# A change to a kernel

A Trainium2 kernel in raw Bass. Each change is traced through the code before it is run; then its result is given, and at the end why.

## The inputs

From the reference program:

~~~python
D_MODEL = 1024
BATCH = 1
SEQ = 512
DEPTH = 1
GRID_W = 64
CTX_LEN = 256
D_SSM = 1024
SSM_HEAD_DIM = 64
SSM_HEADS = D_SSM // SSM_HEAD_DIM
SSM_GROUPS = 2
SSM_STATE = 128
SSM_CONV = 3
SSD_CHUNK = 128
D_HYENA = 1024
HY_ORDER = 2
HY_SHORT = 3
HY_EMB = 33
HY_BANDS = (HY_EMB - 1) // 2
HY_FILTER_WIDTH = 64
HY_DECAY_TARGET = 1e-2
HY_FAST_DECAY = 0.3
HY_SLOW_DECAY = 1.5
N_EXPERTS = 64
TOP_K = 6
N_EXPERT_GROUPS = 8
TOPK_GROUPS = 4
D_EXPERT = 256
D_SHARED = 256
ROUTED_SCALE = 2.5
EXPERT_BLOCK = 128
NORM_EPS = 1e-6
N_ADA = 6
N_XB = D_SSM + SSM_GROUPS * SSM_STATE
N_XBC = D_SSM + 2 * SSM_GROUPS * SSM_STATE
N_DT = 2 * SSM_HEADS
N_Z = D_SSM
N_HY = (HY_ORDER + 1) * D_HYENA
N_GATE = 2 * D_MODEL
N_IN = N_XBC + N_DT + N_Z + N_HY + N_GATE
IN_SPLITS = (N_XBC, N_XBC + N_DT, N_XBC + N_DT + N_Z, N_XBC + N_DT + N_Z + N_HY)
kernel_name = 'hyena_ssd_moe_prefix_dit_block'
F32 = jnp.float32
~~~

The reference program's inputs, by name, type and shape:

~~~text
x: float32 [1, 512, 1024]
c: float32 [1, 1024]
ctx: float32 [1, 256, 1024]
c_ctx: float32 [1024]
ada_w: float32 [1, 1024, 6144]
ada_b: float32 [1, 6144]
norm1_g: float32 [1, 1024]
norm2_g: float32 [1, 1024]
w_in: float32 [1, 1024, 7712]
ssm_conv_w: float32 [1, 3, 1536]
ssm_conv_b: float32 [1, 1536]
ssm_dt_bias: float32 [1, 2, 16]
ssm_a_log: float32 [1, 2, 16]
ssm_d: float32 [1, 16]
ssm_norm_g: float32 [1, 1024]
w_ssm_out: float32 [1, 1024, 1024]
hy_conv_w: float32 [1, 3, 3072]
hy_conv_b: float32 [1, 3072]
hy_w1: float32 [1, 33, 64]
hy_b1: float32 [1, 64]
hy_w2: float32 [1, 64, 64]
hy_b2: float32 [1, 64]
hy_w3: float32 [1, 64, 64]
hy_b3: float32 [1, 64]
hy_freq: float32 [1, 3, 64]
hy_w_out: float32 [1, 64, 4096]
hy_decay: float32 [1, 2, 1024]
hy_bias: float32 [1, 2, 1024]
w_hy_out: float32 [1, 1024, 1024]
w_o: float32 [1, 1024, 1024]
router_w: float32 [1, 1024, 64]
router_bias: float32 [1, 64]
e_w_gate: float32 [1, 64, 1024, 256]
e_w_up: float32 [1, 64, 1024, 256]
e_w_down: float32 [1, 64, 256, 1024]
sh_w_gate: float32 [1, 1024, 256]
sh_w_up: float32 [1, 1024, 256]
sh_w_down: float32 [1, 256, 1024]
final_g: float32 [1024]
~~~

## The kernel

This version passes the check below. Parts that the changes do not touch are left out, as marked.

~~~python
from contextlib import ExitStack
import concourse.bass as bass
from concourse import mybir
ALU = mybir.AluOpType
ACT = mybir.ActivationFunctionType
AX = mybir.AxisListType
F32 = mybir.dt.float32
I32 = mybir.dt.int32
U32 = mybir.dt.uint32
P = 128
D = 1024
KD = D // P
L = 512
LT_ = L // P
# ... lines 15 to 18 left out
D_XBC = D + 2 * GROUPS * NS
N_HY = 3 * D
EPS = 1e-6
HQ = 256
W_CHUNK = 256
RING = 4
E, TOPK, DE = 64, 6, 256
EG, TOPG = 8, 4
SCALE_R = 2.5
PAIR_STRIDE = 8
PAD_PAIR = L * PAIR_STRIDE
MAX_BLOCKS = E + (L * TOPK - E) // P
# ... lines 31 to 33 left out
TP_HI = 6.28125
TP_LO = TWO_PI - TP_HI
ROUND_MAGIC = 12582912.0
PI_SAFE = 3.1415925
COLS = {}
_at = 0
for _n, _w in (("c", 8), ("c_ctx", 8), ("norm1_g", 8), ("ada_b", 16), ("ssm_norm_g", 8),
               ("ssm_w", 36), ("ssm_b", 12), ("hy_w", 72), ("hy_b", 24), ("neg_t", 4), ("not_t0", 4),
               ("mlp", 6), ("jcol", 1)):
    COLS[_n] = (_at, _at + _w)
    _at += _w
N_COLS = _at
ADA_EARLY = [("ada", j) for j in range(8)]
# ... lines 47 to 66 stand in the diff
for _m in range(12):
    _kind = ("xs", _m) if _m < 8 else ("B", _m - 8) if _m < 10 else ("C", _m - 10)
    SSM_TILES.append((AT_XBC + _m // 2, _m % 2, "ssm", _m, False) + _kind)
    if _m < 10:
        SSM_TILES.append((AT_XBC + _m // 2, _m % 2, "ssm", _m, True) + _kind)
HY_TILES = []
for _i in range(24):
    _part, _m = ("v", _i) if _i < 8 else ("p0", _i - 8) if _i < 16 else ("p1", _i - 16)
    _conv = {"v": 16, "p0": 0, "p1": 8}[_part] + _m
    HY_TILES.append((AT_HY + _i // 2, _i % 2, "hy", _conv, False, _part, _m))
def col(cols, name, i=0, n=1):
    at = COLS[name][0] + i
    return cols[:, at:at + n]
# ... lines 80 to 83 left out
def build(nc, d):
    with ExitStack() as ctx:
# ... lines 86 to 88 left out
        class Region:
            def __init__(self, at):
                self.at = at
            def take(self, *shape, parts=P, dtype=F32):
                n = 1
                for s in shape:
                    n *= s
                v = arena[0:parts, self.at:self.at + n]
                self.at += n
                assert self.at <= arena_len, self.at
                if dtype is not F32:
                    v = v.bitcast(dtype)
                if len(shape) == 1:
                    return v
                names = "abcd"[:len(shape)]
                sizes = {k: s for k, s in zip(names, shape)}
                return v.rearrange(f"p ({' '.join(names)}) -> p {' '.join(names)}", **sizes)
        fixed = Region(0)
# ... lines 107 to 113 left out
        small = fixed.take(64)
        ring_at = fixed.at
# ... lines 116 to 119 left out
        r = Region(phase_at)
        xin = r.take(TA, D)
        junk = r.take(D)
        modrow = r.take(2, W_CHUNK, parts=2)
        r = Region(phase_at)
        xs_tok = r.take(TA, D)
# ... lines 126 to 128 left out
        zs = r.take(LT_, D)
        xdt = r.take(2, 2, D)
        xdte = r.take(D)
        sb_in = r.take(LT_, D)
        sf_in = r.take(D)
# ... lines 134 to 138 left out
        y1 = r.take(D)
        y2 = r.take(D)
# ... lines 141 to 147 left out
        v_ss = small[:, 0:8]
        v_rstd = small[:, 8:16]
        ssd_end = r.at
        r = Region(phase_at)
# ... lines 152 to 155 left out
        v_tok = r.take(LT_, D)
        p0_tok = r.take(LT_, D)
# ... lines 158 to 175 left out
        r = Region(phase_at)
        gates = r.take(2, KD, L)
        mergedT = r.take(KD, L)
        x1 = r.take(LT_, D)
        after_x1 = r.at
        r.take(KD, L)
        rows = r.take(4, D)
        h2 = r.take(LT_, D)
        squares2 = r.take(D)
# ... lines 185 to 189 left out
        pair_ids = r.take(LT_ * TOPK, dtype=I32)
        sg = r.take(2, DE)
        r = Region(ring_at)
        gu_w = r.take(3, KD, 2 * DE)
        down_w = r.take(3, 2, D)
# ... lines 195 to 211 left out
        w_tok = r.take(LT_, TOPK)
# ... lines 213 to 221 left out
        dest_k = r.take(LT_, TOPK)
        dest_i = r.take(LT_ * TOPK, dtype=I32)
# ... lines 224 to 230 left out
        idx_g = r.take(2, 1, dtype=I32)
        idx_s = r.take(2, 1, dtype=I32)
        onehot = r.take(TOPK, E)
        assert r.at <= phase_at + 2 * KD * L, r.at
        r = Region(phase_at + 2 * KD * L)
        shg = r.take(2, L)
        hh = r.take(2, DE)
        hhT = r.take(2, 2, P)
        yo = r.take(2, D)
        assert r.at <= phase_at + 3 * KD * L, r.at
        r = Region(after_x1)
        xg = r.take(2, D)
# ... lines 243 to 249 stand in the diff
        x_out = [h2[:, 1], h2[:, 2], h2[:, 3], rows[:, 0]]
        def sem(name):
            return ctx.enter_context(nc.semaphore(name))
        s_const = sem("constants_loaded")
        s_x = sem("x_loaded")
        s_ring = [sem(f"ring_loaded_{i}") for i in range(RING)]
        s_pe = sem("phases_ended")
        s_silu_c = sem("silu_c_ready")
        s_modmm = sem("mod_rows_summed")
        s_modrow = sem("mod_row_copied")
        s_modtr = sem("mod_rows_turned")
        s_mod = sem("mod_columns_ready")
# ... lines 262 to 329 left out
        s_mp = sem("merge_tile_summed")
        s_gt = sem("gate_ready")
        s_mg = sem("merge_tile_gated")
# ... lines 333 to 364 left out
        s_shx = sem("shared_output_added")
        s_pi = sem("pool_index_ready")
        s_pseen = sem("pool_waits_met")
        s_gu = sem("block_hidden_summed")
        s_sg = sem("block_silu_done")
        s_h = sem("block_hidden_ready")
        s_th = sem("hidden_turned")
        s_hte = sem("hiddenT_copied")
        s_xt = sem("rows_turned")
        s_xea = sem("rowsT_low_copied")
        s_xeb = sem("rowsT_high_copied")
        s_ym = sem("block_output_summed")
# ... lines 377 to 383 stand in the diff
        s_xz = sem("rows_cleared")
        s_gul = [sem(f"gate_up_loaded_{u}") for u in range(2)]
# ... lines 386 to 392 stand in the diff
        h2_dram = nc.dram_tensor("h2_rows", (L, D), F32, kind="Internal").ap()
# ... lines 394 to 402 stand in the diff
        for g, t in enumerate(SSM_TILES):
            freed[t[0]] = (s_proj, g + 1)
        for j in range(4):
            freed[AT_Z + j] = (s_zmm, 4 * (LT_ - 1) + j + 1)
        for g, t in enumerate(HY_TILES):
            freed[t[0]] = (s_proj, len(SSM_TILES) + g + 1)
        for n in range(32):
            freed[merge_item(n)] = (s_mp, n + 1)
        for m in range(16):
            freed[late_item(m)] = (s_part, m + 1)
        tiles = SSM_TILES + HY_TILES
        def ring_wait(eng, item):
            eng.wait_ge(s_ring[item % RING], 16 * (item // RING + 1))
        def phase_end(eng, n):
            eng.sem_inc(s_pe, 1)
            eng.wait_ge(s_pe, 4 * n)
        V = nc.vector
# ... lines 420 to 426 stand in the diff
            return sum(t[5] in ("xs", "B", "v", "p0") for t in tiles[:g])
        def silu_before(g):
            return sum(t[2] == "ssm" for t in tiles[:g])
        def in_ring(t):
            return t[5] in ("xs", "v", "p0") or (t[5] == "B" and t[4])
        def conv_out(g):
            item, c, conv, ct, is_ctx, what, m = tiles[g]
            n = LC if is_ctx else L
            if in_ring(tiles[g]):
                return (acc if conv == "ssm" else acc_hy)[:, sum(map(in_ring, tiles[:g])) % 3, 0:n]
            return {"B": BT, "C": CT, "p1": p1T}[what][:, m, :]
        def project_pe(pe, g, first):
            item, c, conv, ct, is_ctx, what, m = tiles[g]
            n, t0 = (LC, L) if is_ctx else (L, 0)
            ring_wait(pe, item)
            if g >= first + 4:
                pe.wait_ge(s_cv, g - 3)
            for k in range(KD):
                mm = nc.tensor.matmul(bank(g % 4)[:, 0:n], ring[:, item % RING, k, c * P:(c + 1) * P],
# ... lines 446 to 454 left out
        def turn_pe(pe, g, first):
# ... lines 456 to 465 left out
            for i in range(CT_ if t[4] else LT_):
                src = conv_out(g)[:, i * P:(i + 1) * P]
                if t[2] == "hy":
                    src = conv_out(g).rearrange("p (h t a) -> p a h t", a=2, h=2)[:, i // 2, i % 2]
                mm = nc.tensor.transpose(bank(4 + j % 2)[:, i * P:(i + 1) * P], src, ident)
            mm.then_inc(s_tr, 1)
        def conv_act(act, g0, g1, first):
            for g in range(g0, g1):
                item, c, conv, ct, is_ctx, what, m = tiles[g]
# ... lines 475 to 481 left out
                nc.scalar.activation(out, bank(g % 4)[:, 0:out.shape[1]], ACT.Identity,
                                     scale=col(cols, conv + "_w", ctn + ct),
# ... lines 484 to 490 left out
        def turned_act(act, g):
# ... lines 492 to 496 left out
            dst = {"xs": xs_tok, "B": B_tok, "v": v_tok, "p0": p0_tok}[t[5]]
            act.wait_ge(s_tr, j + 1)
            nc.scalar.copy(dst[:, t0:t0 + n, t[6] * P:(t[6] + 1) * P],
                           bank(4 + j % 2)[:, 0:n * P].rearrange("p (t c) -> p t c", c=P)).then_inc(s_te, 1)
        def conv_dve(dve, g0, g1):
            for g in range(g0, g1):
                item, c, conv, ct, is_ctx, what, m = tiles[g]
# ... lines 504 to 512 left out
        def mod_chunk(pe, n, item):
            ring_wait(pe, item)
# ... lines 515 to 518 left out
            for k in range(KD):
                mm = nc.tensor.matmul(bank(n % 2)[0:2, 0:W_CHUNK], silu_c[:, k, :], ring[:, item % RING, k, :],
# ... lines 521 to 559 left out
        def state_dve(dve, link, u):
# ... lines 561 to 563 left out
            src, dst = {0: (None, sf_in), 1: (sf_in, sf_in), 2: (None, sb_in[:, 3]),
# ... lines 565 to 567 left out
            if src is None:
                nc.vector.tensor_copy(heads(dst), new).then_inc(s_stu, 1)
            else:
                link(nc.vector.tensor_tensor(heads(dst), heads(src),
                                             over(ecs[:, c, 64 + 16 * dirn:80 + 16 * dirn], HD), ALU.mult))
                nc.vector.tensor_tensor(heads(dst), new, heads(dst), ALU.add).then_inc(s_stu, 1)
# ... lines 574 to 615 left out
        def gate_squares(act, c):
            act.wait_ge(s_yc, c + 1)
            for g in range(GROUPS):
                if 2 * c + g >= 1:
                    act.wait_ge(s_vss, 2 * c + g)
                nc.scalar.activation(squares, zs[:, c, g * 512:(g + 1) * 512], ACT.Square,
                                     accum_out=v_ss[:, 2 * c + g:2 * c + g + 1]).then_inc(s_vss, 1)
        HY_STEPS = [(q + i, o) for q in range(0, D // HQ, 2) for o in range(2) for i in range(2)]
# ... lines 624 to 632 left out
        def mlp_act(act, layer):
# ... lines 634 to 636 left out
            nc.scalar.activation(sin_arg, bank(6)[0:64, :], ACT.Identity, scale=col(cols, "mlp", 3 + layer)[0:64],
                                 bias=small[0:64, 48 + layer:49 + layer]).then_inc(s_arg, 1)
# ... lines 639 to 647 left out
        def rows_dma(act, s):
            q, o = HY_STEPS[s]
            c0 = o * D + q * HQ
# ... lines 651 to 654 left out
            src = d["hy_w_out"].rearrange("p (a n) -> p a n", a=2)[:, :, c0:c0 + HQ]
            act.dma_start(w_f, src).then_inc(s_rows, 16)
# ... lines 657 to 673 left out
        def filter_act(act, s):
# ... lines 675 to 677 left out
            for a in range(LT_):
                last = nc.scalar.activation(window[:, a, :], decay_row, ACT.Exp, scale=col(cols, "neg_t", a))
            last.then_inc(s_win, 1)
# ... lines 681 to 684 left out
            nc.scalar.activation(h_bwd[:, 0, :], ps[:, b, HQ:], ACT.Identity, scale=col(cols, "not_t0", 0))
# ... lines 686 to 702 left out
        def transform_pe(cos_of, sin_of, done):
            for ft in range(2):
                for par in range(2):
                    for cs, src in enumerate((cos_of, sin_of)):
                        for h in range(2):
                            a = 2 * par + h
                            mm = nc.tensor.matmul(bank(4 + 2 * ft + par)[:, cs * HQ:(cs + 1) * HQ],
                                                  dft_f[:, cs, a, ft * P:(ft + 1) * P], src[:, a, :],
# ... lines 711 to 732 left out
        def mirror_dve(dve, s, copied, dst, done):
            dve.wait_ge(copied, 2 * s + 2)
            even = ps[:, 4:8, :].rearrange("p (f e) n -> p f e n", e=2)[:, :, 0, :]
            nc.vector.tensor_tensor(dst[:, 0], even, odd, ALU.add)
            nc.vector.tensor_tensor(dst[:, 1], even, odd, ALU.subtract).then_inc(done, 1)
# ... lines 738 to 776 left out
        def inverse_dve(dve, s):
            q, o = HY_STEPS[s]
            dve.wait_ge(s_imm, s + 1)
            cs = slice(q * HQ, (q + 1) * HQ)
            if o == 0:
                nc.vector.tensor_tensor(v_tok[:, :, cs], ps[:, 0:4, 0:HQ], p0_tok[:, :, cs], ALU.mult).then_inc(s_iv, 1)
            else:
                for h in range(2):
                    p1 = p1T[:, 2 * q + h, :].rearrange("p (t a) -> p a t", a=2)
                    last = nc.vector.tensor_tensor(p1, bank(h).rearrange("p (a t) -> p a t", a=2), p1, ALU.mult)
                last.then_inc(s_iv, 1)
        def merge_pe(pe, n):
            item, c = merge_item(n), n % 2
            src = hT[:, :, 0:L] if n < 16 else p1T if n < 24 else yT
            ring_wait(pe, item)
            if 4 <= n < 20:
                pe.wait_ge(s_gt, n - 3)
            elif n >= 20:
                pe.wait_ge(s_mg, n - 19)
            for k in range(KD):
                mm = nc.tensor.matmul(bank(4 + n % 4), ring[:, item % RING, k, c * P:(c + 1) * P], src[:, k, :],
                                      start=(k == 0), stop=(k == KD - 1))
            mm.then_inc(s_mp, 1)
        def late_part(dve, link, m):
            item = late_item(m)
            ring_wait(dve, item)
            if m >= 2:
                dve.wait_ge(s_rowmm, m - 1)
            part, w = mod_part[:, m % 2, :], ring[:, item % RING]
            link(V.tensor_scalar(part, w[:, 0, :], silu_c[:, 0, 0:1], None, ALU.mult))
            for k in range(1, KD):
                last = V.scalar_tensor_tensor(part, w[:, k, :], silu_c[:, k, 0:1], part, ALU.mult, ALU.add)
                if k < KD - 1:
                    link(last)
            last.then_inc(s_part, 1)
        def late_spread(pe, m):
            pe.wait_ge(s_part, m + 1)
            if m >= 2:
                pe.wait_ge(s_row, m - 1)
            nc.tensor.matmul(bank(m % 2)[:, 0:W_CHUNK], ones, mod_part[:, m % 2, :], start=True,
                             stop=True).then_inc(s_rowmm, 1)
        def late_row(dve, link, m):
            sec, cs = m // 4, slice((m % 4) * W_CHUNK, (m % 4 + 1) * W_CHUNK)
            row, total = rows[:, sec, cs], bank(m % 2)[:, 0:W_CHUNK]
            dve.wait_ge(s_rowmm, m + 1)
            if m == 0:
                dve.wait_ge(s_rowin, 32)
            if sec == 2:
                link(V.scalar_tensor_tensor(row, total, 1.0, row, ALU.add, ALU.add))
                V.tensor_tensor(row, row, n2_row[:, cs], ALU.mult).then_inc(s_row, 1)
            else:
                V.tensor_tensor(row, total, row, ALU.add).then_inc(s_row, 1)
# ... lines 829 to 851 left out
        def route_dve(dve, link, t):
            dve.wait_ge(s_sc0, t + 1)
            link(V.tensor_tensor(sel[:, t, 0:E], scores[:, t], bias_row, ALU.add))
            for g in range(EG):
                last = V.max(grp8[:, g, :], sel[:, t, g * 8:(g + 1) * 8])
            link(last)
# ... lines 858 to 867 left out
            V.tensor_copy(top_rep[:, 0:TOPK], top8[:, t, 0:TOPK])
# ... lines 869 to 879 left out
            mm.then_inc(s_gu, 1)
        def turn_hidden(pe, u):
            for f in range(2):
                mm = nc.tensor.transpose(bank(2)[:, (2 * u + f) * P:(2 * u + f + 1) * P],
                                         hh[:, u, f * P:(f + 1) * P], ident)
            mm.then_inc(s_th, 1)
        def down(pe, u, half):
            for f in range(2):
                mm = nc.tensor.matmul(bank(5 + half), hhT[:, u, f, :], down_w[:, u, f, half * 512:(half + 1) * 512],
                                      start=(f == 0), stop=(f == 1))
            mm.then_inc(s_ym, 1)
        def rowsT_low(u):
# ... lines 892 to 897 stand in the diff
            for dst, src in ((ident, d["ident"]), (tri_le, d["tri_le"]), (tri_gt, d["tri_gt"]),
                             (tri_ge, d["tri_ge"]), (tri_lt, d["tri_lt"]), (cols[:, 0:N_COLS], d["cols"])):
                sp.dma_start(dst, src).then_inc(s_const, 16)
            for i in range(2):
                item = i
                sp.dma_start(ring[:, item % RING], d["ada"][item]).then_inc(s_ring[item % RING], 16)
            for t in range(TA):
                src = d["x"][t * P:(t + 1) * P, :] if t < LT_ else d["ctx"][(t - LT_) * P:(t - LT_ + 1) * P, :]
                sp.dma_start(xin[:, t], src).then_inc(s_x, 16)
            for item in range(2, N_RING):
                name, chunk = RING_ITEMS[item]
                if item >= RING:
                    sp.wait_ge(*freed[item - RING])
                sp.dma_start(ring[:, item % RING], d[name][chunk]).then_inc(s_ring[item % RING], 16)
                if item == AT_XBC + 1:
                    sp.wait_ge(s_pe, 4)
                    sp.dma_start(w_dt, d["w_dt"]).then_inc(s_w_dt, 16)
                    sp.dma_start(rows_ssd, d["rows_ssd"].partition_broadcast(P)).then_inc(s_w_dt, 16)
                if item == AT_HY + 3:
                    sp.wait_ge(s_pe, 8)
                    sp.dma_start(zpos, d["zpos"]).then_inc(s_hyin, 16)
                    sp.dma_start(hy_w1, d["hy_w1"]).then_inc(s_hyin, 16)
                    sp.dma_start(hy_w23, d["hy_w23"]).then_inc(s_hyin, 16)
                if item == AT_HY + 5:
                    sp.dma_start(dft_f, d["dft_f"]).then_inc(s_dft, 16)
                    sp.dma_start(dft_i, d["dft_i"]).then_inc(s_dft, 16)
                if item == AT_GATE + 6:
# ... lines 925 to 931 stand in the diff
                    sp.dma_start(iota_row, d["iota64"]).then_inc(s_rw, 16)
                    sp.dma_start(pair_ids, d["pair_ids"]).then_inc(s_rw, 16)
            sp.wait_ge(s_mp, 32)
            sp.dma_start(gu_w[:, 2], d["sh_gu"]).then_inc(s_shl, 16)
            sp.dma_start(down_w[:, 2], d["sh_down"]).then_inc(s_shl, 16)
            for t in range(LT_):
                sp.wait_ge(s_h2, t + 1)
                sp.dma_start(h2_dram[t * P:(t + 1) * P, :], h2[:, t]).then_inc(s_h2st, 16)
            sp.wait_ge(s_brow, 2)
            for u in range(2):
                e = nc.sync.value_load(erow[0:1, u:u + 1], min_val=0, max_val=E - 1)
                sp.dma_start(gu_w[:, u], d["w_gu"][bass.ds(e, 1)].rearrange("a p k n -> p (a k) n")).then_inc(s_gul[u], 16)
                sp.dma_start(down_w[:, u], d["w_down"][bass.ds(e, 1)].rearrange("a p k n -> p (a k) n")).then_inc(s_dnl[u], 16)
            steps_n = nc.sync.value_load(nstep[0:1, 0:1], min_val=1, max_val=NPAIR_IT)
            with sp.Fori(1, NPAIR_IT) as i:
                with sp.If(i < steps_n):
                    for u in range(2):
                        e = nc.sync.value_load(erow[0:1, bass.ds(i * 2 + u, 1)], min_val=0, max_val=E - 1)
                        sp.wait_ge(s_gu, i * 2 + u - 1)
                        sp.wait_ge(s_brow, 2)
                        sp.dma_start(gu_w[:, u], d["w_gu"][bass.ds(e, 1)].rearrange("a p k n -> p (a k) n")).then_inc(s_gul[u], 16)
                        sp.wait_ge(s_ym, i * 4 + 2 * u - 2)
                        sp.wait_ge(s_brow, 2)
                        sp.dma_start(down_w[:, u], d["w_down"][bass.ds(e, 1)].rearrange("a p k n -> p (a k) n")).then_inc(s_dnl[u], 16)
            for u in range(2):
# ... lines 957 to 966 stand in the diff
            sp.wait_ge(s_out, 16 * LT_)
        @block.gpsimd
        def _(pool):
            nc.gpsimd.memset(ones[:, :], 1.0).then_inc(s_const, 16)
            pool.wait_ge(s_const, 16 * 7)
            phase_end(pool, 1)
            for u, (dirn, c) in enumerate(STATE_UPDATES[:7]):
                pool_xdte(pool, u, dirn, c)
            for c in range(LT_):
                pool.wait_ge(s_te, SSM_TURNED)
                for dirn in range(2):
                    if c >= 2:
# ... lines 979 to 1005 left out
            for m in range(8):
                pool.wait_ge(s_mg, 8 + m + 1)
                nc.gpsimd.tensor_tensor(mergedT[:, m, :], mergedT[:, m, :], gates[:, 1, m, :], ALU.add).then_inc(s_mga, 1)
# ... lines 1009 to 1015 left out
            for c in range(LT_ * TOPK):
# ... lines 1017 to 1019 left out
            pool.wait_ge(s_scat, 16 * LT_ * TOPK)
# ... lines 1021 to 1034 left out
            with pool.Fori(0, NPAIR_IT) as i:
                with pool.If(i < steps_n):
# ... lines 1037 to 1040 left out
                        nc.gpsimd.tensor_copy(idx_g[:, u], tokens[:, bass.ds(i * 2 + 2 + u, 1)]).then_inc(s_pi, 1)
                        pool.wait_ge(s_pi, i * 4 + u + 3)
                        pool.sem_inc(s_pseen, 1)
                        gather_rows(u, None).then_inc(s_xg[u], 16)
                    for u in range(2):
                        pool.wait_ge(s_sca[u], i * 16)
                        pool.wait_ge(s_slot, 16)
                        nc.gpsimd.tensor_copy(idx_s[:, u], slots[:, bass.ds(i * 2 + u, 1)]).then_inc(s_pi, 1)
                        pool.wait_ge(s_pi, i * 4 + u + 5)
                        pool.wait_ge(s_yea, i * 2 + u + 1)
                        pool.wait_ge(s_yeb, i * 2 + u + 1)
                        pool.sem_inc(s_pseen, 1)
                        nc.gpsimd.indirect_dma_start(
# ... lines 1054 to 1059 stand in the diff
            for j in range(8):
                mod_chunk(pe, j, AT_ADA1 + j)
            for k in range(KD):
                for part, (t0, n) in enumerate(((0, LT_), (LT_, CT_))):
                    g = 2 * k + part
                    if k == 0:
                        pe.wait_ge(s_xn, t0 + n)
                    if g >= 4:
                        pe.wait_ge(s_hT, g - 3)
                    for t in range(n):
                        mm = nc.tensor.transpose(bank(4 + g % 4)[:, t * P:(t + 1) * P],
                                                 xin[:, t0 + t, k * P:(k + 1) * P], ident)
                    mm.then_inc(s_htr, 1)
# ... lines 1073 to 1133 left out
            for g in range(N_SSM, N_SSM + HY_EARLY):
# ... lines 1135 to 1146 left out
            conv_pe(pe, N_SSM, N_SSM + 4, N_SSM, HY_EARLY)
# ... lines 1148 to 1163 left out
                signal_pe(pe, s)
                if s >= 1:
                    inverse_pe(pe, s - 1)
                if s < N_STEPS - 1:
                    spectrum_pe(pe, s + 1)
                if s < N_STEPS - 2:
                    filter_pe(pe, s + 2)
            pe.wait_ge(s_ub, N_STEPS)
            for n in range(2):
                merge_pe(pe, n)
            inverse_pe(pe, N_STEPS - 1)
            for n in range(2, 4):
                merge_pe(pe, n)
# ... lines 1177 to 1185 stand in the diff
                for j in range(4):
                    n = 4 * t + j
                    if t == 0:
                        ring_wait(pe, AT_WO + j)
                    if n >= 4:
                        pe.wait_ge(s_x1, n - 3)
                    for k in range(KD):
                        mm = nc.tensor.matmul(bank(n % 4)[:, 0:W_CHUNK], mergedT[:, k, t * P:(t + 1) * P],
                                              ring[:, (AT_WO + j) % RING, k, :], start=(k == 0), stop=(k == KD - 1))
                    mm.then_inc(s_xmm, 1)
                    if t >= 1 and j == 2:
                        turn_h2(pe, t - 1)
# ... lines 1198 to 1218 left out
            for t in range(LT_):
                for half in range(2):
                    n = 2 * t + half
# ... lines 1222 to 1226 left out
                    for f in range(2):
                        mm = nc.tensor.matmul(bank(6 + half), shg[:, f, t * P:(t + 1) * P],
                                              down_w[:, 2, f, half * 512:(half + 1) * 512], start=(f == 0), stop=(f == 1))
# ... lines 1230 to 1260 left out
        def _(act):
# ... lines 1262 to 1264 left out
            for t in range(TA):
# ... lines 1266 to 1268 left out
                nc.scalar.activation(junk, xin[:, t], ACT.Square,
                                     accum_out=small[:, 16 + t:17 + t]).then_inc(s_ss, 1)
            act.wait_ge(s_rs, 1)
            nc.scalar.activation(small[:, 32:32 + TA], small[:, 24:24 + TA], ACT.Sqrt).then_inc(s_rs, 1)
            mod_rows_act(act, 0, 8)
            act.wait_ge(s_mod, 4)
            for k in range(KD):
                for part, (t0, n) in enumerate(((0, L), (L, LC))):
                    g = 2 * k + part
                    act.wait_ge(s_htr, g + 1)
                    nc.scalar.activation(hT[:, k, t0:t0 + n], bank(4 + g % 4)[:, 0:n], ACT.Identity,
                                         scale=scale1[:, k, part:part + 1],
# ... lines 1281 to 1286 left out
            nc.scalar.activation(dtw[:, 2], dtw[:, 1], ACT.Exp, scale=-1.0).then_inc(s_dta, 1)
# ... lines 1288 to 1312 left out
            nc.scalar.activation(v_rstd, v_rstd, ACT.Sqrt).then_inc(s_vr, 1)
            for m in range(KD):
                act.wait_ge(s_ytr, m + 1)
                nc.scalar.activation(yT[:, m, :], bank(4 + m % 4), ACT.Identity,
                                     scale=col(cols, "ssm_norm_g", m)).then_inc(s_yT, 1)
# ... lines 1318 to 1341 left out
            for n in range(16):
                act.wait_ge(s_mp, n + 1)
                nc.scalar.activation(gates[:, n // 8, n % 8, :], bank(4 + n % 4), ACT.Sigmoid).then_inc(s_gt, 1)
            for t in range(LT_ + 1):
                if t >= 1:
                    h2T_act(act, t - 1)
                if t < LT_:
# ... lines 1349 to 1351 left out
                    nc.scalar.activation(squares2, x1[:, t], ACT.Square,
                                         accum_out=small[:, 16 + t:17 + t]).then_inc(s_ss2, 1)
                    act.wait_ge(s_rs2, 2 * t + 1)
                    nc.scalar.activation(small[:, 32 + t:33 + t], small[:, 24 + t:25 + t],
                                         ACT.Sqrt).then_inc(s_rs2, 1)
# ... lines 1357 to 1362 left out
            rowsT_low(0).then_inc(s_xea, 1)
            act.wait_ge(s_xt, 2)
            rowsT_low(1).then_inc(s_xea, 1)
            steps_n = nc.scalar.value_load(nstep[0:1, 0:1], min_val=1, max_val=NPAIR_IT)
            with act.Fori(0, NPAIR_IT) as i:
                with act.If(i < steps_n):
                    for u in range(2):
                        act.wait_ge(s_gu, i * 2 + u + 1)
                        nc.scalar.activation(sg[:, u, :], bank(u)[:, 0:DE], ACT.Silu).then_inc(s_sg, 1)
                    for u in range(2):
                        act.wait_ge(s_xt, i * 2 + u + 3)
                        rowsT_low(u).then_inc(s_xea, 1)
# ... lines 1375 to 1387 stand in the diff
            def link(ins):
                steps[0] += 1
                ins.then_inc(s_dve, 1)
                dve.wait_ge(s_dve, steps[0])
            dve.wait_ge(s_const, 16 * 7)
            dve.wait_ge(s_ss, TA)
            V.tensor_scalar(small[:, 24:24 + TA], small[:, 16:16 + TA], 1.0 / D, EPS, ALU.mult,
                            ALU.add).then_inc(s_rs, 1)
            dve.wait_ge(s_rs, 2)
            link(V.reciprocal(small[:, 40:40 + TA], small[:, 32:32 + TA]))
            for t in range(TA):
                V.tensor_scalar(xin[:, t], xin[:, t], small[:, 40 + t:41 + t], None, ALU.mult).then_inc(s_xn, 1)
# ... lines 1400 to 1418 left out
            link(V.reciprocal(dtw[:, 1], dtw[:, 3]))
# ... lines 1420 to 1439 left out
            for c in range(LT_):
                for q in range(4):
# ... lines 1442 to 1446 left out
                    if q in (1, 2):
                        dve.wait_ge(s_off, 2 * c + q)
                        dst = y1 if q == 1 else y2
                        V.tensor_tensor(dst.rearrange("p (h e) -> p h e", e=HD),
# ... lines 1451 to 1466 left out
            V.tensor_scalar(v_rstd, v_ss, 1.0 / 512, EPS, ALU.mult, ALU.add).then_inc(s_vr, 1)
            dve.wait_ge(s_vr, 2)
            link(V.reciprocal(v_rstd, v_rstd))
# ... lines 1470 to 1475 left out
            V.tensor_tensor(small[0:64, 48:51], col(cols, "mlp", 0, 3)[0:64], col(cols, "mlp", 3, 3)[0:64],
# ... lines 1477 to 1488 left out
            filter_dve(dve, link, 1)
            conv_dve(dve, N_ALL - 1, N_ALL)
            for s in range(N_STEPS):
                mirror_dve(dve, s, s_uod, u4, s_ub)
                product_dve(dve, s)
                if s >= 1:
                    inverse_dve(dve, s - 1)
                fold_dve(dve, s)
                if s < N_STEPS - 1:
                    mirror_dve(dve, s + 1, s_kod, spec, s_kb)
                if s < N_STEPS - 2:
                    filter_dve(dve, link, s + 2)
# ... lines 1501 to 1519 stand in the diff
            dve.wait_ge(s_mga, 8)
            V.memset(grp[:, 8:16], SENTINEL)
            V.memset(grp_rep, SENTINEL)
            V.memset(top_rep, SENTINEL)
            link(V.memset(sel[:, :, E:E + 8], SENTINEL))
            for t in range(LT_):
                for j in range(4):
                    n = 4 * t + j
                    cs = slice(j * W_CHUNK, (j + 1) * W_CHUNK)
                    dve.wait_ge(s_xmm, n + 1)
                    link(V.tensor_tensor(xmix[:, n % 2, :], bank(n % 4)[:, 0:W_CHUNK], rows[:, 0, cs], ALU.mult))
                    V.tensor_tensor(x1[:, t, cs], x1[:, t, cs], xmix[:, n % 2, :], ALU.add).then_inc(s_x1, 1)
                dve.wait_ge(s_ss2, t + 1)
                V.tensor_scalar(small[:, 24 + t:25 + t], small[:, 16 + t:17 + t], 1.0 / D, EPS, ALU.mult,
                                ALU.add).then_inc(s_rs2, 1)
                dve.wait_ge(s_rs2, 2 * t + 2)
                link(V.reciprocal(small[:, 40 + t:41 + t], small[:, 32 + t:33 + t]))
                link(V.scalar_tensor_tensor(h2[:, t], x1[:, t], small[:, 40 + t:41 + t], rows[:, 2],
                                            ALU.mult, ALU.mult))
                V.tensor_tensor(h2[:, t], h2[:, t], rows[:, 1], ALU.add).then_inc(s_h2, 1)
# ... lines 1540 to 1568 left out
            for t in range(LT_):
                link(V.tensor_tensor(onehot, each(iota_row, TOPK), over(idx_f[:, t, 0:TOPK], E), ALU.is_equal))
                V.tensor_tensor(chosen[:, 0], onehot, each(dest[:, t], TOPK), ALU.mult)
                link(V.tensor_tensor(chosen[:, 1], onehot, each(scores[:, t], TOPK), ALU.mult))
                V.tensor_reduce(dest_k[:, t], chosen[:, 0], AX.X, ALU.add)
                link(V.tensor_reduce(w_tok[:, t], chosen[:, 1], AX.X, ALU.add))
            V.tensor_copy(dest_i, dest_k.rearrange("p t k -> p (t k)")).then_inc(s_dst, 1)
            link(V.tensor_reduce(w_sum, w_tok, AX.X, ALU.add))
            link(V.reciprocal(w_sum, w_sum))
            link(V.scalar_tensor_tensor(w_tok, w_tok, SCALE_R, over(w_sum, TOPK), ALU.mult, ALU.mult))
            dve.wait_ge(s_bt, 1)
            V.tensor_copy(erow, bank(4)[0:1, 0:P]).then_inc(s_brow, 1)
            for t in range(LT_):
                for half in range(2):
                    n = 2 * t + half
                    cs = slice(half * 512, (half + 1) * 512)
                    dve.wait_ge(s_shy, n + 1)
                    link(V.tensor_tensor(acc2[:, 0, cs], bank(6 + half), rows[:, 3, cs], ALU.mult))
                    V.tensor_tensor(x1[:, t, cs], x1[:, t, cs], acc2[:, 0, cs], ALU.add).then_inc(s_shx, 1)
# ... lines 1588 to 1594 left out
            with dve.Fori(0, NPAIR_IT) as i:
                with dve.If(i < steps_n):
                    for u in range(2):
                        dve.wait_ge(s_sg, i * 2 + u + 1)
                        V.tensor_tensor(hh[:, u, :], bank(u)[:, DE:2 * DE], sg[:, u, :], ALU.mult).then_inc(s_h, 1)
                    for u in range(2):
                        dve.wait_ge(s_th, i * 2 + u + 1)
                        V.tensor_copy(hhT[:, u], bank(2)[:, 2 * u * P:(2 * u + 2) * P].rearrange(
                            "p (f n) -> p f n", f=2)).then_inc(s_hte, 1)
                        dve.wait_ge(s_xt, i * 2 + u + 3)
                        rowsT_high(u).then_inc(s_xeb, 1)
                        dve.wait_ge(s_ym, i * 4 + 2 * u + 2)
                        dve.wait_ge(s_sca[u], i * 16)
# ... lines 1608 to 1627 stand in the diff
    from concourse.bass_utils import run_bass_kernel_spmd
    arrays = host_arrays(inputs, np)
    nc = bacc.Bacc("TRN2", target_bir_lowering=False, num_devices=1)
    d = {n: nc.dram_tensor("in_" + n, a.shape, mybir.dt.from_np(a.dtype), kind="ExternalInput").ap()
         for n, a in arrays.items()}
    d["out"] = nc.dram_tensor("out_x", (L, D), F32, kind="ExternalOutput").ap()
    build(nc, d)
    r = run_bass_kernel_spmd(nc, [{"in_" + n: a for n, a in arrays.items()}], core_ids=[0])
    return r.results[0]["out_x"].reshape(1, L, D)
def host_arrays(inputs, np):
    x = {k: np.asarray(v) for k, v in inputs.items()}
    def chunks(w, n):
        k = w.shape[0] // P
# ... lines 1641 to 1644 left out
    w_in = x["w_in"][0]
# ... lines 1646 to 1655 left out
    named = {"c": x["c"], "c_ctx": x["c_ctx"], "norm1_g": x["norm1_g"], "ada_b": x["ada_b"].reshape(-1)[0:2 * D],
# ... lines 1657 to 1668 left out
    out = {
# ... lines 1670 to 1672 left out
        "ada": chunks(x["ada_w"][0], W_CHUNK),
        "w_in": chunks(np.concatenate([w_in[:, 0:n_x], w_in[:, n_x + n_dt:]], axis=1), W_CHUNK),
        "w_dt": chunks(w_in[:, n_x:n_x + n_dt], n_dt)[0],
        "rows_ssd": np.concatenate([x["ssm_dt_bias"].reshape(-1), x["ssm_a_log"].reshape(-1),
                                    x["ssm_d"].reshape(-1)]),
        "ada_b_late": x["ada_b"].reshape(-1)[2 * D:], "norm2_g": x["norm2_g"].reshape(-1),
        "w_hy_out": chunks(x["w_hy_out"][0], W_CHUNK), "w_ssm_out": chunks(x["w_ssm_out"][0], W_CHUNK),
# ... lines 1680 to 1688 left out
        "w_down": np.ascontiguousarray(x["e_w_down"][0].reshape(E, 2, P, D).transpose(0, 2, 1, 3)),
        "sh_gu": np.ascontiguousarray(
            np.stack([x["sh_w_gate"][0], x["sh_w_up"][0]], axis=1).reshape(KD, P, 2 * DE).transpose(1, 0, 2)),
        "sh_down": np.ascontiguousarray(x["sh_w_down"][0].reshape(2, P, D).transpose(1, 0, 2)),
        "pair_ids": ((np.arange(LT_)[None, :, None] * P + np.arange(P)[:, None, None]) * PAIR_STRIDE
                     + np.arange(TOPK)[None, None, :]).reshape(P, LT_ * TOPK).astype(np.int32),
# ... lines 1695 to 1697 left out
~~~

## The check

Each version is built for the chip and then run in the instruction-level simulator with its race detector on. The run must end, and the outputs must be finite and agree with the reference within bounds. A version can fail by a data race, a semaphore race, a deadlock, NaN or inf, wrong values, a read of memory that it has not written, or a refusal by the build. The simulator fills memory that was never written with NaN and refuses most reads of bytes that still belong to an earlier tile.

## Change 1, to the kernel above

~~~diff
--- before.py
+++ after.py
@@ -47,20 +47,17 @@
 XBC_CHUNKS = [("w_in", j) for j in range(6)]
 Z_CHUNKS = [("w_in", j) for j in range(6, 10)]
 HY_CHUNKS = [("w_in", 10 + j) for j in (8, 9, 10, 11, 0, 1, 2, 3, 4, 5, 6, 7)]
-GATE_CHUNKS = [c for j in range(8) for c in (("w_in", 22 + j), ("ada", 8 + 2 * j), ("ada", 9 + 2 * j))]
-HYO_CHUNKS = [("w_hy_out", j) for j in range(4)]
-SSO_CHUNKS = [("w_ssm_out", j) for j in range(4)]
+MERGE_CHUNKS = ([("w_in", 22 + j) for j in range(8)] + [("w_hy_out", j) for j in range(4)]
+                + [("w_ssm_out", j) for j in range(4)])
+MERGE_CHUNKS = [c for j in range(16) for c in (MERGE_CHUNKS[j], ("ada", 8 + j))]
 WO_CHUNKS = [("w_o", j) for j in range(4)]
-RING_ITEMS = (ADA_EARLY + XBC_CHUNKS + Z_CHUNKS + HY_CHUNKS + GATE_CHUNKS + HYO_CHUNKS + SSO_CHUNKS
-              + WO_CHUNKS)
+RING_ITEMS = (ADA_EARLY + XBC_CHUNKS + Z_CHUNKS + HY_CHUNKS + MERGE_CHUNKS + WO_CHUNKS)
 AT_ADA1 = 0
 AT_XBC = AT_ADA1 + 8
 AT_Z = AT_XBC + 6
 AT_HY = AT_Z + 4
 AT_GATE = AT_HY + 12
-AT_HYO = AT_GATE + 24
-AT_SSO = AT_HYO + 4
-AT_WO = AT_SSO + 4
+AT_WO = AT_GATE + 32
 N_RING = AT_WO + 4
 assert N_RING == len(RING_ITEMS)
 SSM_TILES = []
@@ -243,7 +240,7 @@
         xgT = r.take(2, KD, P)
         chosen = xgT[:, 0].rearrange("p k n -> p (k n)")[:, 0:2 * TOPK * E].rearrange(
             "p (a k e) -> p a k e", a=2, k=TOPK)
-        y_in = Region(ring_at).take(2, TOPK, D)
+        y_in = Region(ring_at).take(3, TOPK, D)
         acc2 = Region(phase_at).take(2, D)
         n2_row = h2[:, 0]
         fin_row = h2[:, 0]
@@ -377,7 +374,11 @@
         s_yea = sem("output_low_copied")
         s_yeb = sem("output_high_copied")
         s_fl = sem("final_gain_loaded")
+        s_cw = sem("token_first_share_ready")
         s_cmb = sem("token_sum_ready")
+        s_cg = sem("token_sum_gated")
+        s_cx = sem("final_residual_ready")
+        s_cx3 = sem("last_final_residual_ready")
         s_ss3 = sem("final_squares_summed")
         s_rs3 = sem("final_rstd_step")
         s_fo = sem("output_tile_ready")
@@ -386,7 +387,7 @@
         s_dnl = [sem(f"down_loaded_{u}") for u in range(2)]
         s_xg = [sem(f"rows_gathered_{u}") for u in range(2)]
         s_sca = [sem(f"outputs_scattered_{u}") for u in range(2)]
-        s_yl = [sem(f"token_outputs_loaded_{u}") for u in range(2)]
+        s_yl = [sem(f"token_outputs_loaded_{u}") for u in range(2 * LT_)]
         s_out = sem("stores_done")
         def bank(b):
             return ps[:, b, :]
@@ -394,9 +395,9 @@
         y_dram = nc.dram_tensor("pair_outputs", (L * PAIR_STRIDE, D), F32, kind="Internal").ap()
         slot_dram = nc.dram_tensor("slot_table", (P * NBLK, 1), I32, kind="Internal").ap()
         def merge_item(n):
-            return AT_GATE + 3 * (n // 2) if n < 16 else AT_HYO + (n - 16) // 2
+            return AT_GATE + 2 * (n // 2)
         def late_item(m):
-            return AT_GATE + 3 * (m // 2) + 1 + m % 2
+            return AT_GATE + 2 * m + 1
         freed = {}
         for j in range(8):
             freed[AT_ADA1 + j] = (s_modmm, j + 1)
@@ -420,7 +421,7 @@
         SSM_TURNED = sum(t[5] != "C" for t in SSM_TILES)
         Z_AHEAD = 11
         N_SSM, N_ALL = len(SSM_TILES), len(tiles)
-        HY_EARLY = 3
+        HY_EARLY = 4
         DT_READY = 4
         STATE_UPDATES = [(0, 4), (0, 5), (1, 5), (1, 4), (1, 3), (1, 2), (1, 1), (0, 0), (0, 1), (0, 2)]
         def turned_before(g):
@@ -892,6 +893,26 @@
             return nc.scalar.copy(xgT[:, u, 0:4, :], bank(3).rearrange("p (k n) -> p k n", k=4))
         def rowsT_high(u):
             return nc.vector.tensor_copy(xgT[:, u, 4:8, :], bank(4).rearrange("p (k n) -> p k n", k=4))
+        def final_act(act, t):
+            if t < LT_ - 1:
+                act.wait_ge(s_cx, t + 1)
+            else:
+                act.wait_ge(s_cx3, 1)
+            if t >= 1:
+                act.wait_ge(s_ss3, t)
+            nc.scalar.activation(squares2, x1[:, t], ACT.Square, accum_out=small[:, 16 + t:17 + t]).then_inc(s_ss3, 1)
+            act.wait_ge(s_rs3, 2 * t + 1)
+            nc.scalar.activation(small[:, 32 + t:33 + t], small[:, 24 + t:25 + t], ACT.Sqrt).then_inc(s_rs3, 1)
+        def final_dve(dve, link, t):
+            dve.wait_ge(s_ss3, t + 1)
+            V.tensor_scalar(small[:, 24 + t:25 + t], small[:, 16 + t:17 + t], 1.0 / D, EPS, ALU.mult,
+                            ALU.add).then_inc(s_rs3, 1)
+            dve.wait_ge(s_rs3, 2 * t + 2)
+            link(V.reciprocal(small[:, 40 + t:41 + t], small[:, 32 + t:33 + t]))
+            if t < LT_ - 1:
+                dve.wait_ge(s_cx, t + 1)
+            V.scalar_tensor_tensor(x_out[t], x1[:, t], small[:, 40 + t:41 + t], fin_row, ALU.mult,
+                                   ALU.mult).then_inc(s_fo, 1)
         block = ctx.enter_context(nc.Block())
         @block.sync
         def _(sp):
@@ -925,7 +946,7 @@
                     sp.wait_ge(s_pe, 12)
                     sp.dma_start(rows, d["ada_b_late"].rearrange("(s c) -> s c", s=4).partition_broadcast(P)).then_inc(s_rowin, 16)
                     sp.dma_start(n2_row, d["norm2_g"].partition_broadcast(P)).then_inc(s_rowin, 16)
-                if item == AT_GATE + 14:
+                if item == AT_GATE + 16:
                     sp.dma_start(x1, d["x"].rearrange("(t p) c -> p t c", p=P)).then_inc(s_x1l, 16)
                     sp.dma_start(router_w, d["router_w"]).then_inc(s_rw, 16)
                     sp.dma_start(bias_row, d["router_bias"].partition_broadcast(P)).then_inc(s_rw, 16)
@@ -957,10 +978,12 @@
                 sp.wait_ge(s_sca[u], steps_n * 16)
             sp.dma_start(fin_row, d["final_g"].partition_broadcast(P)).then_inc(s_fl, 16)
             for t in range(LT_):
-                if t >= 2:
-                    sp.wait_ge(s_cmb, t - 1)
-                src = y_dram.rearrange("(t p k) c -> t p k c", p=P, k=PAIR_STRIDE)[t, :, 0:TOPK, :]
-                sp.dma_start(y_in[:, t % 2], src).then_inc(s_yl[t % 2], 16)
+                if t >= 3:
+                    sp.wait_ge(s_cmb, t - 2)
+                for half in range(2):
+                    ks = slice(half * 3, half * 3 + 3)
+                    src = y_dram.rearrange("(t p k) c -> t p k c", p=P, k=PAIR_STRIDE)[t, :, ks, :]
+                    sp.dma_start(y_in[:, t % 3, ks], src).then_inc(s_yl[2 * t + half], 16)
             for t in range(LT_):
                 sp.wait_ge(s_fo, t + 1)
                 sp.dma_start(d["out"][t * P:(t + 1) * P, :], x_out[t]).then_inc(s_out, 16)
@@ -1054,6 +1077,13 @@
                             out=y_dram, out_offset=bass.IndirectOffsetOnAxis(ap=idx_s[:, u], axis=0),
                             in_=yo[:, u], in_offset=None, bounds_check=PAD_PAIR - 1,
                             oob_is_err=False).then_inc(s_sca[u], 16)
+            for t in range(LT_ - 1):
+                pool.wait_ge(s_cmb, t + 1)
+                if t >= 1:
+                    pool.wait_ge(s_cx, t)
+                nc.gpsimd.tensor_tensor(acc2[:, t % 2], acc2[:, t % 2], rows[:, 3], ALU.mult).then_inc(s_cg, 1)
+                pool.wait_ge(s_cg, t + 1)
+                nc.gpsimd.tensor_tensor(x1[:, t], x1[:, t], acc2[:, t % 2], ALU.add).then_inc(s_cx, 1)
         @block.tensor
         def _(pe):
             pe.wait_ge(s_const, 16 * 7)
@@ -1177,9 +1207,10 @@
             phase_end(pe, 3)
             for n in range(4, 32):
                 merge_pe(pe, n)
-                if 5 <= n < 21 and n % 2:
-                    late_spread(pe, n - 5)
-                    late_spread(pe, n - 4)
+                if n >= 5 and n % 2:
+                    late_spread(pe, (n - 5) // 2)
+            for m in range(14, 16):
+                late_spread(pe, m)
             pe.wait_ge(s_mga, 8)
             pe.wait_ge(s_row, 16)
             for t in range(LT_):
@@ -1375,13 +1406,15 @@
                         act.wait_ge(s_ym, i * 4 + 2 * u + 1)
                         act.wait_ge(s_sca[u], i * 16)
                         nc.scalar.copy(yo[:, u, 0:512], bank(5)).then_inc(s_yea, 1)
-            for t in range(LT_):
-                act.wait_ge(s_cmb, t + 1)
+            for t in range(LT_ + 1):
+                if t < LT_:
+                    act.wait_ge(s_yl[2 * t], 16)
+                    if t >= 2:
+                        act.wait_ge(s_cx, t - 1)
+                    nc.scalar.activation(acc2[:, t % 2], y_in[:, t % 3, 0, :], ACT.Identity,
+                                         scale=w_tok[:, t, 0:1]).then_inc(s_cw, 1)
                 if t >= 1:
-                    act.wait_ge(s_ss3, t)
-                nc.scalar.activation(squares2, x1[:, t], ACT.Square, accum_out=small[:, 16 + t:17 + t]).then_inc(s_ss3, 1)
-                act.wait_ge(s_rs3, 2 * t + 1)
-                nc.scalar.activation(small[:, 32 + t:33 + t], small[:, 24 + t:25 + t], ACT.Sqrt).then_inc(s_rs3, 1)
+                    final_act(act, t - 1)
         @block.vector
         def _(dve):
             steps = [0]
@@ -1501,19 +1534,17 @@
             inverse_dve(dve, N_STEPS - 1)
             dve.wait_ge(s_iv, N_STEPS)
             phase_end(dve, 3)
-            for j in range(9):
-                if j < 8:
-                    late_part(dve, link, 2 * j)
-                    late_part(dve, link, 2 * j + 1)
+            for j in range(16):
+                late_part(dve, link, j)
+                for n in range(2 * j, 2 * j + 2) if j >= 8 else ():
+                    i = n - 16
+                    dst = mergedT[:, i, :] if i < 8 else gates[:, 1, i - 8, :]
+                    dve.wait_ge(s_gt, i + 1)
+                    dve.wait_ge(s_mp, n + 1)
+                    V.tensor_tensor(dst, bank(4 + n % 4), gates[:, i // 8, i % 8, :], ALU.mult).then_inc(s_mg, 1)
                 if j >= 1:
-                    late_row(dve, link, 2 * j - 2)
-                    late_row(dve, link, 2 * j - 1)
-            for n in range(16):
-                dve.wait_ge(s_mp, 16 + n + 1)
-                dst = mergedT[:, n, :] if n < 8 else gates[:, 1, n - 8, :]
-                if n == 0:
-                    dve.wait_ge(s_gt, 16)
-                V.tensor_tensor(dst, bank(4 + n % 4), gates[:, n // 8, n % 8, :], ALU.mult).then_inc(s_mg, 1)
+                    late_row(dve, link, j - 1)
+            late_row(dve, link, 15)
             dve.wait_ge(s_row, 16)
             dve.wait_ge(s_x1l, 16)
             dve.wait_ge(s_rw, 64)
@@ -1608,20 +1639,24 @@
                         V.tensor_copy(yo[:, u, 512:1024], bank(6)).then_inc(s_yeb, 1)
             dve.wait_ge(s_fl, 16)
             for t in range(LT_):
-                a, b = acc2[:, 0], acc2[:, 1]
-                dve.wait_ge(s_yl[t % 2], 16 * (t // 2 + 1))
-                link(V.tensor_scalar(a, y_in[:, t % 2, 0, :], w_tok[:, t, 0:1], None, ALU.mult))
+                a = acc2[:, t % 2]
+                dve.wait_ge(s_cw, t + 1)
                 for k in range(1, TOPK):
-                    link(V.scalar_tensor_tensor(a, y_in[:, t % 2, k, :], w_tok[:, t, k:k + 1], a, ALU.mult, ALU.add))
-                link(V.tensor_tensor(b, a, rows[:, 3], ALU.mult))
-                V.tensor_tensor(x1[:, t], x1[:, t], b, ALU.add).then_inc(s_cmb, 1)
-                dve.wait_ge(s_ss3, t + 1)
-                V.tensor_scalar(small[:, 24 + t:25 + t], small[:, 16 + t:17 + t], 1.0 / D, EPS, ALU.mult,
-                                ALU.add).then_inc(s_rs3, 1)
-                dve.wait_ge(s_rs3, 2 * t + 2)
-                link(V.reciprocal(small[:, 40 + t:41 + t], small[:, 32 + t:33 + t]))
-                V.scalar_tensor_tensor(x_out[t], x1[:, t], small[:, 40 + t:41 + t], fin_row, ALU.mult,
-                                       ALU.mult).then_inc(s_fo, 1)
+                    if k == 1:
+                        dve.wait_ge(s_yl[2 * t], 16)
+                    if k == 3:
+                        dve.wait_ge(s_yl[2 * t + 1], 16)
+                    last = V.scalar_tensor_tensor(a, y_in[:, t % 3, k, :], w_tok[:, t, k:k + 1], a, ALU.mult, ALU.add)
+                    if k < TOPK - 1:
+                        link(last)
+                last.then_inc(s_cmb, 1)
+                if t == LT_ - 1:
+                    dve.wait_ge(s_cmb, LT_)
+                    link(V.tensor_tensor(a, a, rows[:, 3], ALU.mult))
+                    V.tensor_tensor(x1[:, t], x1[:, t], a, ALU.add).then_inc(s_cx3, 1)
+                if t >= 1:
+                    final_dve(dve, link, t - 1)
+            final_dve(dve, link, LT_ - 1)
 def kernel(**inputs):
     import numpy as np
     import concourse.bacc as bacc
~~~

### Trace

1. The diff, hunk by hunk.
- Ring order: gate, hy_out and ssm_out chunks are interleaved one to one with ada chunks; AT_WO = AT_GATE + 32 (24 + 4 + 4 before, the same).
- `y_in` grows from 2 to 3 slots at ring_at.
- New semaphores s_cw, s_cg, s_cx, s_cx3; s_yl becomes eight.
- merge_item and late_item are remapped; HY_EARLY goes 3 to 4.
- final_act and final_dve helpers are added.
- SP: the x1 load trigger moves to AT_GATE+16; y_in loads go in halves.
- Pool: a gate and residual loop for t = 0..2.
- PE: one late_spread per odd n, then m = 14, 15.
- ACT: first share plus final_act. DVE: interleaved late/merge loop and a new final loop.

2. Ring map. merge_item(n) = AT_GATE + 2*(n//2) gives 0..30 even; late_item(m) = AT_GATE+2m+1 gives 1..31 odd. MERGE_CHUNKS[j] for j = 0..7 is the gates (n<16), 8..11 hy_out (n 16..23), 12..15 ssm_out (n 24..31). src is chosen with the same limits. The second MERGE_CHUNKS comprehension reads the old list: at module level the element expression would look up the global MERGE_CHUNKS, which is rebound only after the list is complete. It closes. ada 8..23 fit m 0..15.

3. freed: merge items are freed at s_mp n+1 (the loop leaves the odd n, both halves done), late at s_part m+1. SP loads item X after item X-4 is freed: merge j+2 needs s_mp >= 2j+2; late m+2 needs s_part >= m+1. SP is in order.

4. Deadlock test of the merge phase. PE: n = 0..3 before phase 3, then n = 4..31, with late_spread((n-5)//2) after odd n. n=5: m=0; n=31: m=13; then 14, 15. All 16 are covered once.
DVE trip j: late_part(j), gated merges 2j and 2j+1 for j>=8, then late_row(j-1).
late_part(j) waits ring item 2j+1, and for j>=2 s_rowmm >= j-1, i.e. spread(j-2), which PE issues after merge n = 2(j-2)+5 = 2j+1. So late_part(j) needs merges through 2j+1, the ring item 2j, already loaded ahead of 2j+1.
Merge n for n>=20 needs s_mg >= n-19. n=20 needs s_mg 1, from DVE trip j=8 (n=16, 17). Trip 8's late_part(8) needs spread(6), after merge 17. Fine. Trip 8 then waits s_mp 17 and 18, and late_row(7), needing spread(7), after merge 19. Merge 19 needs s_gt 16: ACT, after merge 15. Fine.
Trip 9: late_part(9) needs spread(7); gates n=18, 19; late_row(8) needs spread(8), after merge 21, which needs s_mg 2, from trip 8. Fine.
Trip 15: late_part(15) needs spread(13), after merge 31, which needs s_mg 12 (trip 13 gives 11, 12). Trip 13's late_row(12) needs spread(12), after merge 29, s_mg 10, from trip 12. Fine. Trip 15 late_row(14) needs spread 14, after merge 31. Fine.

5. Do the ring loads follow? Item 2j+1 needs item 2j-3 (late j-2) freed, and everything before it on SP: item 2j needs merge j-2 freed, s_mp >= 2j-2. late_part(j-2) is complete by then. At AT_GATE+16 SP only starts loads into x1; any inner wait there is unseen. The `item == AT_GATE + 6` branch waits s_pe 12, and needs items 0..6 loaded; items 4..6 need merges 0, 1 (n=0..3, done before phase 3) and late parts 0, 1. Item 5 needs s_part >= 1, from late_part(0), which runs after phase_end(dve, 3). Item 6 needs s_mp 4. Item 4 needs s_mp 2, before the phase. PE's phase_end(3) comes after n=3, needing items 0 and 2. Closed. SP's wait for s_pe 12 is after items 5 and 6; phase 3 needs PE, ACT, DVE and Pool only.

6. The rows load arrives after the item-6 branch; late_row(0) waits s_rowin 32 in trip 1. late_part(1) needs item 3 only. Spread(0) is after merge 5, item 4. Then item 7 follows. Closed. late_part(2) needs item 5: loaded. No loop.

7. Race on the ring and banks. Spread(m) writes bank m%2, waiting s_row >= m-1, i.e. row m-2 done. Banks 0, 1 are disjoint from merge banks 4..7. inverse_pe(last) used banks 0..3 or others before s_iv and phase 3. mod_part slot m%2 is rewritten by late_part after s_rowmm m-1 (spread m-2 done). Merge bank 4+n%4 for n>=20 waits s_mg n-19 (merge n-4 gated). Merge 16..19 wait s_gt n-3.
Does late_part(1) run right after late_part(0) with no hazard? Different slots. late_row(j-1) follows an unlinked gated multiply on other addresses. In late_row sec 2, row is linked. Later `dve.wait_ge(s_row, 16)` covers them.

8. Gating DVE: dst mergedT[:, i], i = n-16, i.e. 0..7 for hy, 8..15 into gates[:,1,i-8]. For i>=8 the in-place gates[:,1] multiply. The wait s_gt i+1 is weaker than 16 but exact for that gate. Pool waits s_mg 8+m+1. mergedT is at phase_at + 2*KD*L; does it overlap what merge 16.. still reads? p1T, yT, hT live elsewhere or not in lines shown; previously dst was written at the same merge indices, after merge 16+n. Now gated n=16 may be written while merges 18 and 19 still read p1T; n>=20 waits on s_mg, as before. Same relation.
mergedT against the x1 load: x1 lies after mergedT, loaded at AT_GATE+16, after s_pe 12 in SP order. The region starts at phase_at, and with s_pe 12 passed the old phase is over. Closed.

9. HY_EARLY = 4. PE runs project for `range(N_SSM, N_SSM + HY_EARLY)` and later `conv_pe(pe, N_SSM, N_SSM + 4, N_SSM, HY_EARLY)`. N_SSM = 12+10 = 22. Project waits s_cv g-3 only for g >= first+4, so four early tiles use banks g%4 = 2, 3, 0, 1 with no wait. With three, banks 2, 3, 0. Is bank 1 free at that time? The z, SSD or yT code in omitted lines decides: yT reads `bank(4 + m % 4)`, banks 4..7, so banks 0..3 seem to be the reserved set, but the SSD users of banks 0..3 and the wait ahead of the early loop are in lines left out. Ring: tiles 22..25 are items AT_HY and AT_HY+1. Item AT_HY+1's second half is now used early, freeing it at s_proj. The HY_EARLY=3 tile already needed item AT_HY+1, so loading is unchanged. s_proj counts g+1, in order. No wait is added that could close a cycle. The constant's uses in conv_pe are unseen.

10. y_in: ring_at + 3*6*1024 = 18432 floats. The earlier 12288; gu_w 3*8*512 = 12288 and down_w 3*2*1024 = 6144 begin at ring_at: sum 18432. So y_in exactly covers gu_w and down_w, and w_tok, taken afterwards from that or another region, stays beyond unless lines 195-211 reset r. The r after down_w continues past 18432, or is restarted elsewhere.
The ring itself is 4*8*256 = 8192. Does the y_in load race with reads of down_w[:, 2] (slot 2, shared) or down_w[:, u]? SP loads y_in after s_sca[u] >= steps_n*16: scatters come after yo copies, after s_ym, after the down matmuls. Shared down matmuls precede on PE, which completes in order. Good. Trailing gathers touch xg, not y_in.

11. The y_in slots: t=3 reuses slot 0 after s_cmb 1 = last k of t=0. ACT's read of k=0 of t=0 precedes through s_cw. Halves ks 0:3 and 3:6: k=1, 2 wait s_yl[2t]; k=3 waits s_yl[2t+1]. Each s_yl gets one 16. Legal.

12. acc2 is at phase_at, 2*1024. ACT writes acc2[:, t%2] for t=0 after s_yl[0], after all blocks, hence after DVE's shared-expert use (x1 additions) in program order? DVE's shared-expert step precedes its blocks, whose s_yeb and s_h are needed for scatter. Good. t>=2 waits s_cx t-1: pool's add of t-2, the last reader. DVE STT in place on a, linked; last increments s_cmb.
Pool waits s_cmb t+1, multiplies, s_cg, adds into x1, s_cx. The Pool same-engine RAW waits s_cg. For t=3: DVE waits s_cmb 4 and increments s_cx3. ACT's write for t=3 waits s_cx 2, slot 1, its pool add of t=1. Good.
s_cg pool: t=1's multiply waits s_cx 1. Pool reaches the loop only after its Fori; rows[:,3] and x1 were finished by DVE: s_cmb implies it.

13. x_out[3] = rows[:, 0], rows[:,3] stays intact. x_out[0..2] = h2[:, 1..3], written after h2 uses; fin_row = h2[:, 0]. h2_dram stores completed long ago since gathers needed them. squares2 is ACT-only.
final_act(t): s_cx t+1; waits s_ss3 t. final_dve(t): s_ss3 t+1, s_rs3 2t+1 then 2t+2. Order: ACT t=0 share, t=1 share + final 0, t=2 share (s_cx 1), final 1, share 3 (s_cx 2), final 2, final 3. DVE: sum 0, sum 1, final 0, sum 2, final 1, sum 3, residual 3, final 2, final 3.
ACT final 0 waits s_rs3 1 from DVE final 0, after sum 1, needing s_cw 2, given before final 0. Trip 2: ACT final 1 needs s_cx 2 (sum 1), DVE final 1 after sum 2 needs s_cw 3, issued before. Final 2 likewise. ACT final 3 needs s_cx3. No cycle.

14. Semaphore race: s_rs3 has two incrementers, ordered strictly by turns: DVE's 2t+1 follows s_ss3 t+1, whose ACT square is issued after ACT's Sqrt t-1, and ACT waited 2t-1. DVE final t-1 waited s_rs3 2t. Ordered. small 24+t, 16+t are per-t columns. `last.then_inc(s_cmb)` with t=3 residual waits s_cmb 4: fine. final_dve(3) reads x1 after s_ss3 4. s_cx3 is separate from s_cx, so no mixed increments. s_cmb t+1 against DVE sum in order on one engine.

15. Operand legality: ACT Identity with scale AP w_tok [128,1], SBUF; Pool tensor_tensor all in SBUF; DVE final accesses SBUF. w_tok is read by ACT: written by DVE and linked, ordered via blocks. Eleven or so extra semaphores: 4 new plus 6 more s_yl; the total is not formable, with a guess near 130.

16. Weighing: no printed line shows a fault. The riskiest piece is HY_EARLY = 4, whose bank 1 and acc users are in omitted lines; the riskiest printed access is ACT's write of acc2[:, t%2], closed by `act.wait_ge(s_cx, t - 1)`. The forecast is a pass.

Verdict before the run: it passes the check (chance of passing: 77 in 100).

### Result

The version passed the check.

## Why change 1 passed

A near version failed with a semaphore race:

~~~text
SemaphoreRace: Activation (I-4292) waits for semaphore $247 token_outputs_loaded_0 >= 16, which can be met by SP (I-350) (incremented it to 16) and also by SP (I-352) (incremented it to 32): on hardware the wait may pass after either.
~~~

From that version to this one:

~~~diff
--- before.py
+++ after.py
@@ -388,5 +388,5 @@
         s_xg = [sem(f"rows_gathered_{u}") for u in range(2)]
         s_sca = [sem(f"outputs_scattered_{u}") for u in range(2)]
-        s_yl = [sem(f"token_outputs_loaded_{u}") for u in range(2)]
+        s_yl = [sem(f"token_outputs_loaded_{u}") for u in range(2 * LT_)]
         s_out = sem("stores_done")
         def bank(b):
@@ -984,7 +984,5 @@
                     ks = slice(half * 3, half * 3 + 3)
                     src = y_dram.rearrange("(t p k) c -> t p k c", p=P, k=PAIR_STRIDE)[t, :, ks, :]
-                    sp.dma_start(y_in[:, t % 3, ks], src).then_inc(s_yl[half], 16)
-                    if half == 0 and t >= 1:
-                        sp.wait_ge(s_yl[1], 16 * t)
+                    sp.dma_start(y_in[:, t % 3, ks], src).then_inc(s_yl[2 * t + half], 16)
             for t in range(LT_):
                 sp.wait_ge(s_fo, t + 1)
@@ -1411,5 +1409,5 @@
             for t in range(LT_ + 1):
                 if t < LT_:
-                    act.wait_ge(s_yl[0], 16 * (t + 1))
+                    act.wait_ge(s_yl[2 * t], 16)
                     if t >= 2:
                         act.wait_ge(s_cx, t - 1)
@@ -1646,7 +1644,7 @@
                 for k in range(1, TOPK):
                     if k == 1:
-                        dve.wait_ge(s_yl[0], 16 * (t + 1))
+                        dve.wait_ge(s_yl[2 * t], 16)
                     if k == 3:
-                        dve.wait_ge(s_yl[1], 16 * (t + 1))
+                        dve.wait_ge(s_yl[2 * t + 1], 16)
                     last = V.scalar_tensor_tensor(a, y_in[:, t % 3, k, :], w_tok[:, t, k:k + 1], a, ALU.mult, ALU.add)
                     if k < TOPK - 1:
~~~

The tightest place is the `y_in` load. SP issues half loads for several tiles with no wait between them: only `if t >= 3:` brings `sp.wait_ge(s_cmb, t - 2)`, so the six halves of tiles 0 to 2 can all be in flight. What keeps it right is `s_yl = [sem(f"token_outputs_loaded_{u}") for u in range(2 * LT_)]` with `.then_inc(s_yl[2 * t + half], 16)`: eight semaphores, one increment each, so a wait for 16 has one possible source.

The near version sent every first half to `s_yl[0]`. SP issued tile 0's half and then tile 1's half, and reached `sp.wait_ge(s_yl[1], 16 * t)` only after issuing the latter. The message names SP increments to 16 and 32 against ACT's wait for 16; the loads are likely those of tiles 0 and 1.

The rule is in the message, and the Trainium skill's DMA page agrees: with two in-flight DMAs on one semaphore, the second's engine completions can fill the first's count.

The kernel before the change shared `s_yl[t % 2]`, but loaded tile t only after `sp.wait_ge(s_cmb, t - 1)`, when tile t-2, the earlier user of that semaphore, had been consumed.

On a chip. No chip run of this version is shown, and a pass in the simulator leaves that open.

The trace in hindsight. The forecast was right. Step 11 decided the semaphore question with "Each s_yl gets one 16", though step 16 named the `acc2` write as the riskiest access instead.

False: step 5, "items 4..6 need merges 0, 1 (n=0..3, done before phase 3) and late parts 0, 1". Items 4 and 6 need the merges; item 5 needs late part 0 alone, and late part 1 frees item 7's slot. Also false in step 5: "At AT_GATE+16 SP only starts loads into x1; any inner wait there is unseen". The whole branch is printed: it also loads `router_w`, `bias_row`, `iota_row` and `pair_ids`, and it holds no wait. False: step 15, "Eleven or so extra semaphores"; 4 plus 6 is ten.

Step 9 rested on left-out lines for bank 1 under `HY_EARLY = 4`, and step 10 for where the region after `down_w` goes. The pass settles both for the simulator only. Step 15's "near 130" is a guess.

To carry over. When a change splits a DMA load into more pieces or deepens its buffering, list the loads that can be in flight at once and check, for each wait that counts some of them, that any other increment of its semaphore is ordered after the wait or after the increments it counts. A wait placed after the second load's issue does not separate them.
